# MoE weight splitting: low halves moved from a Pool/Vector pair to Vector alone, with new semaphore accounting

A Trainium2 kernel in raw Bass, reviewed for correctness before it was run.

## The reference

~~~python
import jax
import jax.numpy as jnp
from jax import lax
import numpy as np
D_MODEL = 1024
BATCH = 1
SEQ = 256
DEPTH = 2
GRID_W = 64
CTX_LEN = 256
CHUNK = 128
Q_BLOCK = 128
ROPE_THETA = 10000.0
EPS = 1e-6
A_GROUPS = 4
A_GROUP_DIM = 128
A_WIDTH = A_GROUPS * A_GROUP_DIM
B_HEADS = 4
B_KV_HEADS = 2
B_HEAD_DIM = 128
B_Q_WIDTH = B_HEADS * B_HEAD_DIM
B_KV_WIDTH = B_KV_HEADS * B_HEAD_DIM
AB_IN_WIDTH = 2 * A_WIDTH + B_Q_WIDTH + 2 * B_KV_WIDTH
AB_OUT_WIDTH = A_WIDTH + B_Q_WIDTH
C_HEADS = 8
C_Q_RANK = 384
C_KV_RANK = 256
C_NOPE = 128
C_ROPE = 64
C_V = 128
D_FF = 2816
N_EXPERTS = 8
TOP_K = 2
D_FF_EXPERT = 3584
kernel_name = 'hybrid_gmlp_gqa_mla_moe_diffusion_trunk'
def rms_norm(x, g):
    xf = x.astype(jnp.float32)
    y = xf * lax.rsqrt(jnp.mean(xf * xf, axis=-1, keepdims=True) + EPS)
    return (y * g.astype(jnp.float32)).astype(x.dtype)
def modulate(x, g, shift, scale):
    return rms_norm(x, g) * (1 + scale) + shift
def split_heads(t, n_heads, head_dim):
    return t.reshape(t.shape[:2] + (n_heads, head_dim))
def axial_rope_table(rows, rot_dim):
    n = rows * GRID_W
    row_idx = jnp.repeat(jnp.arange(rows, dtype=jnp.float32), GRID_W)
    col_idx = jnp.tile(jnp.arange(GRID_W, dtype=jnp.float32), rows)
    n_freq = rot_dim // 4
    inv_freq = ROPE_THETA ** (-jnp.arange(n_freq, dtype=jnp.float32) / n_freq)
    ang = jnp.stack([row_idx[:, None] * inv_freq, col_idx[:, None] * inv_freq], axis=1)
    ang = jnp.broadcast_to(ang[:, :, None, :], (n, 2, 2, n_freq)).reshape(n, rot_dim)
    return jnp.cos(ang), jnp.sin(ang)
def apply_rope(x, cos, sin):
    d = x.shape[-1]
    xs = x.reshape(x.shape[:-1] + (2, 2, d // 4))
    rot = jnp.stack([-xs[..., 1, :], xs[..., 0, :]], axis=-2).reshape(x.shape)
    out = x.astype(jnp.float32) * cos[None, :, None, :] + rot.astype(jnp.float32) * sin[None, :, None, :]
    return out.astype(x.dtype)
def block_attention(q, k, v, scale):
    bsz, s, kh, g, dk = q.shape
    nb = s // Q_BLOCK
    qb = jnp.moveaxis(q.reshape(bsz, nb, Q_BLOCK, kh, g, dk), 1, 0)
    def attend(q_blk):
        sc = jnp.einsum('bqhgd,bthd->bhgqt', q_blk, k, preferred_element_type=jnp.float32) * scale
        p = jax.nn.softmax(sc, axis=-1).astype(v.dtype)
        return jnp.einsum('bhgqt,bthd->bqhgd', p, v)
    o = lax.map(attend, qb)
    return jnp.moveaxis(o, 0, 1).reshape(bsz, s, kh, g, v.shape[-1])
def chunk_spatial_gating(u, v, norm_g, ws, bs):
    u = jax.nn.gelu(u)
    v = jax.nn.gelu(v)
    bsz, n, _ = v.shape
    vg = rms_norm(v.reshape(bsz, n, A_GROUPS, A_GROUP_DIM), norm_g.reshape(A_GROUPS, A_GROUP_DIM))
    vc = vg.reshape(bsz, n // CHUNK, CHUNK, A_GROUPS, A_GROUP_DIM)
    mixed = jnp.einsum('gij,bnjgc->bnigc', ws, vc) + bs.T[:, :, None]
    return u * mixed.reshape(bsz, n, A_WIDTH)
def mixer_gmlp_gqa(h_lat, h_ctx, w_in, a_norm_g, a_ws, a_bs, q_norm_g, k_norm_g, w_out, cos, sin, need_ctx):
    bsz, n, _ = h_lat.shape
    cuts = [A_WIDTH, 2 * A_WIDTH, 2 * A_WIDTH + B_Q_WIDTH, 2 * A_WIDTH + B_Q_WIDTH + B_KV_WIDTH]
    group = B_HEADS // B_KV_HEADS
    scale = B_HEAD_DIM ** -0.5
    u_l, v_l, q_l, k_l, val_l = jnp.split(h_lat @ w_in, cuts, axis=-1)
    if need_ctx:
        u_c, v_c, q_c, k_c, val_c = jnp.split(h_ctx @ w_in, cuts, axis=-1)
    else:
        k_c, val_c = jnp.split(h_ctx @ w_in[:, cuts[2]:], [B_KV_WIDTH], axis=-1)
    k_c = rms_norm(split_heads(k_c, B_KV_HEADS, B_HEAD_DIM), k_norm_g)
    val_c = split_heads(val_c, B_KV_HEADS, B_HEAD_DIM)
    k_l = apply_rope(rms_norm(split_heads(k_l, B_KV_HEADS, B_HEAD_DIM), k_norm_g), cos, sin)
    q_l = apply_rope(rms_norm(split_heads(q_l, B_HEADS, B_HEAD_DIM), q_norm_g), cos, sin)
    keys = jnp.concatenate([k_l, k_c], axis=1)
    vals = jnp.concatenate([split_heads(val_l, B_KV_HEADS, B_HEAD_DIM), val_c], axis=1)
    o_l = block_attention(q_l.reshape(bsz, n, B_KV_HEADS, group, B_HEAD_DIM), keys, vals, scale)
    a_l = chunk_spatial_gating(u_l, v_l, a_norm_g, a_ws, a_bs)
    y_l = jnp.concatenate([a_l, o_l.reshape(bsz, n, B_Q_WIDTH)], axis=-1) @ w_out
    if not need_ctx:
        return y_l, None
    nc = h_ctx.shape[1]
    q_c = rms_norm(split_heads(q_c, B_HEADS, B_HEAD_DIM), q_norm_g)
    o_c = block_attention(q_c.reshape(bsz, nc, B_KV_HEADS, group, B_HEAD_DIM), k_c, val_c, scale)
    a_c = chunk_spatial_gating(u_c, v_c, a_norm_g, a_ws, a_bs)
    y_c = jnp.concatenate([a_c, o_c.reshape(bsz, nc, B_Q_WIDTH)], axis=-1) @ w_out
    return y_l, y_c
def mla_keys_values(h, w_dkv, kv_norm_g, w_ukv, cos, sin):
    bsz, n, _ = h.shape
    kv_in = h @ w_dkv
    c_kv = rms_norm(kv_in[..., :C_KV_RANK], kv_norm_g)
    k_rope = kv_in[..., C_KV_RANK:][:, :, None, :]
    if cos is not None:
        k_rope = apply_rope(k_rope, cos, sin)
    kv = (c_kv @ w_ukv).reshape(bsz, n, C_HEADS, C_NOPE + C_V)
    k_nope, v = kv[..., :C_NOPE], kv[..., C_NOPE:]
    k = jnp.concatenate([k_nope, jnp.broadcast_to(k_rope, (bsz, n, C_HEADS, C_ROPE))], axis=-1)
    return k, v
def mla_queries(h, w_dq, q_norm_g, w_uq, cos, sin):
    bsz, n, _ = h.shape
    c_q = rms_norm(h @ w_dq, q_norm_g)
    q = (c_q @ w_uq).reshape(bsz, n, C_HEADS, C_NOPE + C_ROPE)
    q_nope, q_rope = q[..., :C_NOPE], q[..., C_NOPE:]
    if cos is not None:
        q_rope = apply_rope(q_rope, cos, sin)
    return jnp.concatenate([q_nope, q_rope], axis=-1)[:, :, :, None, :]
def mixer_mla(h_lat, h_ctx, w_dq, q_norm_g, w_uq, w_dkv, kv_norm_g, w_ukv, w_o, cos, sin, need_ctx):
    bsz, n, _ = h_lat.shape
    scale = (C_NOPE + C_ROPE) ** -0.5
    k_c, v_c = mla_keys_values(h_ctx, w_dkv, kv_norm_g, w_ukv, None, None)
    k_l, v_l = mla_keys_values(h_lat, w_dkv, kv_norm_g, w_ukv, cos, sin)
    q_l = mla_queries(h_lat, w_dq, q_norm_g, w_uq, cos, sin)
    o_l = block_attention(q_l, jnp.concatenate([k_l, k_c], axis=1), jnp.concatenate([v_l, v_c], axis=1), scale)
    y_l = o_l.reshape(bsz, n, C_HEADS * C_V) @ w_o
    if not need_ctx:
        return y_l, None
    nc = h_ctx.shape[1]
    q_c = mla_queries(h_ctx, w_dq, q_norm_g, w_uq, None, None)
    o_c = block_attention(q_c, k_c, v_c, scale)
    y_c = o_c.reshape(bsz, nc, C_HEADS * C_V) @ w_o
    return y_l, y_c
def swiglu(h, w_in, w_out):
    g, u = jnp.split(h @ w_in, 2, axis=-1)
    return (jax.nn.silu(g) * u) @ w_out
def moe_swiglu(h, router, w_in, w_out):
    logits = jnp.einsum('bnd,de->bne', h, router).astype(jnp.float32)
    top_logit, top_idx = lax.top_k(logits, TOP_K)
    top_w = jax.nn.softmax(top_logit, axis=-1)
    gates = jnp.sum(jax.nn.one_hot(top_idx, N_EXPERTS, dtype=jnp.float32) * top_w[..., None], axis=-2)
    out = jnp.zeros_like(h)
    for e in range(N_EXPERTS):
        out = out + gates[..., e:e + 1].astype(h.dtype) * swiglu(h, w_in[e], w_out[e])
    return out
def setup_inputs(seed: int = 0) -> dict:
    key = jax.random.key(seed)
    keys = iter(jax.random.split(key, 40))
    f32 = jnp.float32
    def normal(shape, scale):
        return jax.random.normal(next(keys), shape, f32) * scale
    def gain(shape):
        return 1.0 + normal(shape, 0.02)
    ne = (DEPTH + 1) // 2
    no = DEPTH // 2
    return {
        'x': normal((BATCH, SEQ, D_MODEL), 1.0),
        'c': normal((BATCH, D_MODEL), 1.0),
        'ctx': normal((BATCH, CTX_LEN, D_MODEL), 1.0),
        'c_ctx': normal((D_MODEL,), 1.0),
        'ada_w': normal((DEPTH, D_MODEL, 6 * D_MODEL), 0.5 * D_MODEL ** -0.5),
        'ada_b': normal((DEPTH, 6 * D_MODEL), 0.02),
        'g_pre_mix': gain((DEPTH, D_MODEL)),
        'g_post_mix': gain((DEPTH, D_MODEL)),
        'g_pre_ffn': gain((DEPTH, D_MODEL)),
        'g_post_ffn': gain((DEPTH, D_MODEL)),
        'ab_w_in': normal((ne, D_MODEL, AB_IN_WIDTH), D_MODEL ** -0.5),
        'a_norm_g': gain((ne, A_WIDTH)),
        'a_ws': normal((ne, A_GROUPS, CHUNK, CHUNK), CHUNK ** -0.5),
        'a_bs': normal((ne, A_GROUPS, CHUNK), 0.02),
        'b_qnorm_g': gain((ne, B_HEAD_DIM)),
        'b_knorm_g': gain((ne, B_HEAD_DIM)),
        'ab_w_out': normal((ne, AB_OUT_WIDTH, D_MODEL), AB_OUT_WIDTH ** -0.5),
        'ffn_w_in': normal((ne, D_MODEL, 2 * D_FF), D_MODEL ** -0.5),
        'ffn_w_out': normal((ne, D_FF, D_MODEL), D_FF ** -0.5),
        'mla_w_dq': normal((no, D_MODEL, C_Q_RANK), D_MODEL ** -0.5),
        'mla_qnorm_g': gain((no, C_Q_RANK)),
        'mla_w_uq': normal((no, C_Q_RANK, C_HEADS * (C_NOPE + C_ROPE)), C_Q_RANK ** -0.5),
        'mla_w_dkv': normal((no, D_MODEL, C_KV_RANK + C_ROPE), D_MODEL ** -0.5),
        'mla_kvnorm_g': gain((no, C_KV_RANK)),
        'mla_w_ukv': normal((no, C_KV_RANK, C_HEADS * (C_NOPE + C_V)), C_KV_RANK ** -0.5),
        'mla_w_o': normal((no, C_HEADS * C_V, D_MODEL), (C_HEADS * C_V) ** -0.5),
        'moe_router': normal((no, D_MODEL, N_EXPERTS), D_MODEL ** -0.5),
        'moe_w_in': normal((no, N_EXPERTS, D_MODEL, 2 * D_FF_EXPERT), D_MODEL ** -0.5),
        'moe_w_out': normal((no, N_EXPERTS, D_FF_EXPERT, D_MODEL), D_FF_EXPERT ** -0.5),
    }
def reference(x, c, ctx, c_ctx, ada_w, ada_b, g_pre_mix, g_post_mix, g_pre_ffn, g_post_ffn,
              ab_w_in, a_norm_g, a_ws, a_bs, b_qnorm_g, b_knorm_g, ab_w_out, ffn_w_in, ffn_w_out,
              mla_w_dq, mla_qnorm_g, mla_w_uq, mla_w_dkv, mla_kvnorm_g, mla_w_ukv, mla_w_o,
              moe_router, moe_w_in, moe_w_out):
    n_ctx = ctx.shape[1]
    rows = x.shape[1] // GRID_W
    cos_b, sin_b = axial_rope_table(rows, B_HEAD_DIM)
    cos_c, sin_c = axial_rope_table(rows, C_ROPE)
    act_lat = jax.nn.silu(c)
    act_ctx = jax.nn.silu(c_ctx)[None, :]
    for layer in range(DEPTH):
        need_ctx = layer < DEPTH - 1
        i = layer // 2
        mod_lat = jnp.split((act_lat @ ada_w[layer] + ada_b[layer])[:, None, :], 6, axis=-1)
        mod_ctx = jnp.split((act_ctx @ ada_w[layer] + ada_b[layer])[:, None, :], 6, axis=-1)
        h_lat = modulate(x, g_pre_mix[layer], mod_lat[0], mod_lat[1])
        h_ctx = modulate(ctx, g_pre_mix[layer], mod_ctx[0], mod_ctx[1])
        if layer % 2 == 0:
            y_lat, y_ctx = mixer_gmlp_gqa(h_lat, h_ctx, ab_w_in[i], a_norm_g[i], a_ws[i], a_bs[i],
                                          b_qnorm_g[i], b_knorm_g[i], ab_w_out[i], cos_b, sin_b, need_ctx)
        else:
            y_lat, y_ctx = mixer_mla(h_lat, h_ctx, mla_w_dq[i], mla_qnorm_g[i], mla_w_uq[i], mla_w_dkv[i],
                                     mla_kvnorm_g[i], mla_w_ukv[i], mla_w_o[i], cos_c, sin_c, need_ctx)
        x = x + mod_lat[2] * rms_norm(y_lat, g_post_mix[layer])
        f_lat = modulate(x, g_pre_ffn[layer], mod_lat[3], mod_lat[4])
        if need_ctx:
            ctx = ctx + mod_ctx[2] * rms_norm(y_ctx, g_post_mix[layer])
            f_ctx = modulate(ctx, g_pre_ffn[layer], mod_ctx[3], mod_ctx[4])
            f_in = jnp.concatenate([f_ctx, f_lat], axis=1)
        else:
            f_in = f_lat
        if layer % 2 == 0:
            f_out = swiglu(f_in, ffn_w_in[i], ffn_w_out[i])
        else:
            f_out = moe_swiglu(f_in, moe_router[i], moe_w_in[i], moe_w_out[i])
        f_out = rms_norm(f_out, g_post_ffn[layer])
        if need_ctx:
            ctx = ctx + mod_ctx[5] * f_out[:, :n_ctx]
            x = x + mod_lat[5] * f_out[:, n_ctx:]
        else:
            x = x + mod_lat[5] * f_out
    return x
_drawn_inputs = setup_inputs
def setup_inputs(seed=0):
    import zlib
    import numpy as np
    out = dict(_drawn_inputs(seed))
    spreads = {}
    factors = {'g_pre_mix': 2.855,
     'g_post_mix': 2.866,
     'g_post_ffn': 5.996,
     'a_norm_g': 3.491,
     'a_bs': 3.044,
     'b_qnorm_g': 8.0,
     'b_knorm_g': 7.067,
     'mla_qnorm_g': 6.852,
     'mla_kvnorm_g': 3.679}
    for name, (base, spread) in spreads.items():
        noise = np.random.default_rng([zlib.crc32(name.encode()), seed]).standard_normal(out[name].shape)
        drawn = base * np.exp(spread * noise) if base else spread * noise
        out[name] = jnp.asarray(drawn.astype(out[name].dtype))
    for name, factor in factors.items():
        out[name] = (out[name] * factor).astype(out[name].dtype)
    return out
~~~

## The kernel before

This version passed the check below.

Parts that the change does not touch are left out, as marked.

~~~python
from contextlib import ExitStack
import numpy as np
import concourse.bass as bass
from concourse import mybir
ALU = mybir.AluOpType
ACT = mybir.ActivationFunctionType
AXX = mybir.AxisListType.X
F32 = mybir.dt.float32
F32R = mybir.dt.float32r
BF16 = mybir.dt.bfloat16
I32 = mybir.dt.int32
U32 = mybir.dt.uint32
P = 128
D = 1024
KD = D // P
SEQ = 256
CTX = 256
NTOK = SEQ + CTX
NB = NTOK // P
LB = SEQ // P
GRID_W = 64
EPS = 1e-6
HD = 128
CROPE = 64
CQ, CKV = 384, 256
D_FF = 2816
NE = 8
D_FFE = 3584
UNIT = 2048
RAW = 6
SPL = 3
FCH = 512
NCH = D_FFE // FCH
TOP = 2
NLATE = 4
VISIT = NCH * 6
KIND = "HLHLHLXL"
RANK = [None, 6, 1, 5, 2, 4, 0, 3]
LEAST = 3
FULLS = [sum(kind in "HX" for kind in KIND[:v]) for v in range(NE + 1)]
LIGHTS = [sum(kind in "XL" for kind in KIND[:v]) for v in range(NE + 1)]
GROUP = {"X": 32, "L": 64}
N_ABIN = [0, 2, 4, 6]
N_ABOUT = 8
N_FIN = 12
N_FOUT = N_FIN + 22
N_MLA = N_FOUT + 11
N_MOE = N_MLA + 13
N_ADA = 48
ADA_AFTER = [2, 2, 2, 2] + [1] * 16 + [0, 0]
ORDER = "a" * 6 + "m" + "a" * 6 + "m" + "aaaam" * 2 + "aaaa" + "m" * 8
ORDER += "".join("mm" + "a" * (ADA_AFTER[2 * j] + ADA_AFTER[2 * j + 1]) for j in range(11)) + "m" * 24
ADA_DONE = [f for f in range(20) if sum(ADA_AFTER[:f + 1]) % 8 == 0]
RAW_M = [u for u, kind in enumerate(ORDER) if kind == "m"]
RAW_A = [u for u, kind in enumerate(ORDER) if kind == "a"]
assert len(RAW_M) == N_MOE and len(RAW_A) == N_ADA
C_ID, C_TRI, C_IOTA = 0, 128, 256
C_CB, C_SB = 512, 768
C_CC, C_SC = 1024, 1152
C_EPS, C_I8 = 1280, 1281
C_D8 = 1289
C_IOL = 1298
C_ST = {"L": 1426, "X": 1490}
C_N = 1522
def constants():
# ... lines 66 to 71 left out
    for kind, g in GROUP.items():
        k[:, C_ST[kind]:C_ST[kind] + g] = np.tile(np.eye(g), (P // g, 1))
# ... lines 74 to 89 left out
def trunk(nc, x, c, ctx, c_ctx, ada_w, ada_b, g_pre_mix, g_post_mix, g_pre_ffn, g_post_ffn,
# ... lines 91 to 94 left out
    with es:
        def sb(name, shape, dt=F32):
            return es.enter_context(nc.sbuf_tensor(name, shape, dt))
        def sem(name):
            return es.enter_context(nc.semaphore(name))
        raw = [sb(f"raw{i}", [P, UNIT]) for i in range(RAW)]
        high = [sb(f"high{i}", [P, UNIT], F32R) for i in range(SPL)]
        low = [sb(f"low{i}", [P, UNIT], F32R) for i in range(SPL)]
        X = sb("X", [P, NB, D])
        ah = sb("ah", [P, KD * NTOK], F32R)
        al = sb("al", [P, KD * NTOK], F32R)
        tmp = sb("tmp", [P, 2 * 512])
        K = sb("K", [P, C_N])
        mixc = sb("mixc", [P, 1280])
        vec = sb("vec", [P, 192])
        modall = sb("modall", [P, 96, 2])
        gcol = sb("gcol", [P, 32])
        grow = sb("grow", [32, P])
        scol = sb("scol", [P, 2, 2, KD, 2])
        sc = sb("sc", [P, 168])
        act2 = sb("act2", [P, KD, 32])
        late = sb("late", [P, 3, NE], I32)
        work = sb("work", [P, 11 * 1024])
        PS = es.enter_context(nc.psum_tensor("PS", [P, 8, 512], F32))
        gg_dram = nc.dram_tensor("gg_scratch", [6, D], F32).ap()
        ident = K[:, C_ID:C_ID + P]
        xn = work[:, 0:LB * D].rearrange("p (b d) -> p b d", b=LB)
        raw_loaded = [sem(f"raw_loaded{i}") for i in range(RAW)]
        high_made = sem("high_made")
        low_made = [sem(f"low_made{i}") for i in range(SPL)]
        unit_used = sem("unit_used")
        ada_used = sem("ada_used")
        def slot(n):
            return RAW_M[n] if n < N_MOE else n + N_ADA
        def raw_free(sp, u, it=0):
            if u < RAW:
                return
            if u - RAW < len(ORDER) and ORDER[u - RAW] == "a":
                sp.wait_ge(ada_used, RAW_A.index(u - RAW) + 1)
            else:
                n = RAW_M.index(u - RAW) if u - RAW < len(ORDER) else u - RAW - N_ADA
                m = makers(n)
                sp.wait_ge(low_made[n % SPL], m * (n // SPL + 1) + it * (2 * m))
        def place(u, src):
            return raw[u % RAW][:, 0:src.shape[1] * src.shape[2]].rearrange("p (a n) -> p a n", a=src.shape[1])
        def load_unit(sp, n, src):
            u = slot(n)
            raw_free(sp, u)
            sp.dma_start(place(u, src), src).then_inc(raw_loaded[u % RAW], 16)
        def expert_unit(sp, v, idx, src):
            u = slot(N_MOE + VISIT * v + idx)
            pv, pi = (v, idx - RAW) if idx >= RAW else (v - 1, VISIT + idx - RAW)
            if pv < 0:
                raw_free(sp, u)
            else:
                if KIND[pv] in "HX":
                    n = N_MOE + VISIT * FULLS[pv] + pi
                    sp.wait_ge(low_made[n % SPL], makers(n) * (n // SPL + 1))
                if KIND[pv] in "XL":
                    sp.wait_ge(s["light_used"], VISIT * LIGHTS[pv] + pi + 1)
            sp.dma_start(place(u, src), src).then_inc(raw_loaded[u % RAW], 16)
        def late_unit(sp, idx, ir, ih, src):
            u = slot(N_MOE + idx)
            n = N_MOE + idx - RAW
            if idx < RAW:
                sp.wait_ge(s["light_used"], VISIT * LIGHTS[NE])
            sp.wait_ge(low_made[n % SPL], makers(n) * (n // SPL + 1) + ih * (2 * makers(n)))
            sp.dma_start(place(u, src), src).then_inc(raw_loaded[u % RAW], 16)
        def load_ada(sp, a):
            u = RAW_A[a]
            layer, g, k = a // 24, a // 8 % 3, a % 8
            raw_free(sp, u)
            sp.dma_start(raw[u % RAW][:, :], ada_w[layer, k * P:(k + 1) * P, g * UNIT:(g + 1) * UNIT]).then_inc(raw_loaded[u % RAW], 16)
        def split_high(act, n, it=(0, 0), width=UNIT):
            u = slot(n)
            act.wait_ge(raw_loaded[u % RAW], 16 * (u // RAW + 1) + it[0] * 16)
            if n >= SPL:
                act.wait_ge(unit_used, n - SPL + 1 + it[1] * 6)
            act.activation(high[n % SPL][:, 0:width], raw[u % RAW][:, 0:width], ACT.Copy).then_inc(high_made, 1)
        def makers(n):
            return 2 if n % SPL == SPL - 1 else 1
        def split_low(eng, n, it, c0, c1):
            eng.wait_ge(high_made, n + 1 + it * 6)
            eng.tensor_tensor(low[n % SPL][:, c0:c1], raw[slot(n) % RAW][:, c0:c1],
                              high[n % SPL][:, c0:c1].bitcast(F32), ALU.subtract).then_inc(low_made[n % SPL], 1)
        def vector_low(dve, n, it=0, width=UNIT):
            split_low(dve, n, it, 0 if makers(n) == 1 else width // 2, width)
        def pool_low(pool, n, it=0, width=UNIT):
            split_low(pool, n, it, 0, width // 2)
        def unit_ready(pe, n, it=0):
            m = makers(n)
            pe.wait_ge(low_made[n % SPL], m * (n // SPL + 1) + it * (2 * m))
        def halves(n, a, width=UNIT):
            return [t[n % SPL][:, 0:width].rearrange("p (a n) -> p a n", a=a) for t in (high, low)]
        def product(pe, o, sh, sl, mh, ml, start, stop):
            pe.matmul(o, sh, mh, start=start, stop=False)
            pe.matmul(o, sh, ml, start=False, stop=False)
            return pe.matmul(o, sl, mh, start=False, stop=stop)
        ahk = ah[:, :].rearrange("p (k t) -> p k t", k=KD)
        alk = al[:, :].rearrange("p (k t) -> p k t", k=KD)
        modv = modall[:, :, :].rearrange("p (l a k) s -> p l a k s", l=2, a=6)
        modc = modv.rearrange("p l (w t) k s -> p l w t k s", w=2)
        rows = [work[:, 8192:8704], mixc[:, 0:512]]
        U = work[:, 4096:6144].rearrange("p (b n) -> p b n", b=NB)
        V = work[:, 6144:8192].rearrange("p (b n) -> p b n", b=NB)
        Q = work[:, 0:2048].rearrange("p (b n) -> p b n", b=NB)
        KV = work[:, 2048:4096].rearrange("p (b n) -> p b n", b=NB)
        qT = work[:, 8192:10240].rearrange("p (h t) -> p h t", h=4)
        kT = work[:, 10240:11264].rearrange("p (h t) -> p h t", h=2)
        HID = work[:, 0:22 * 512].rearrange("p (f t) -> p f t", f=22)
        knT = work[:, 4096:8192].rearrange("p (h t) -> p h t", h=8)
        qnT = work[:, 8192:10240].rearrange("p (h t) -> p h t", h=8)
        krT = work[:, 10240:10752]
        V1 = work[:, 0:4096].rearrange("p (b n) -> p b n", b=NB)
        cqn = work[:, 0:768].rearrange("p (b n) -> p b n", b=2)
        ckvn = work[:, 768:1792].rearrange("p (b n) -> p b n", b=NB)
        kr2 = work[:, 1792:2304].rearrange("p (b n) -> p b n", b=NB)
        qrt = work[:, 2304:3328].rearrange("p (b n) -> p b n", b=2)
        rot = work[:, 4096:5120]
        GG = work[:, 4096:6144].rearrange("p (a n) -> p a n", a=2)
        ACC = work[:, 2048:4096].rearrange("p (b n) -> p b n", b=2)
        GGm = work[:, 4096:5120]
        sg = work[:, 5120:6144].rearrange("p (a n) -> p a n", a=2)
        hh = work[:, 6144:7168].rearrange("p (a n) -> p a n", a=2)
        yg = work[:, 7168:8192]
        SEL = work[:, 8192:8448].rearrange("p (b n) -> p b n", b=2)
        SELT = work[:, 8448:8704]
        RT = work[:, 8704:8768].rearrange("p (k n) -> p k n", k=KD)
# ... lines 223 to 231 left out
        LSEL = mixc[:, 512:768].rearrange("p (b n) -> p b n", b=2)
        LSELT = mixc[:, 768:1024]
# ... lines 234 to 236 left out
        XC = X[:, 2:4, :].rearrange("p b d -> p (b d)")
# ... lines 238 to 246 left out
        for name in """consts_loaded pack_loaded x_loaded mixc_loaded gg_loaded gg_stored
# ... lines 248 to 254 left out
                qr_done qr_copied qr_ready qr_turned qr_moved qn_done qn_moved kv_done kv_moved
                logits_done route1 route_exp mask_made pos_done route_ready
                sel_made gathered selt_done xg_scaled xg_high xg_ready selt_copied
                esilu_made h_made ht_done ht_high ht_ready y_gated scattered acc_made
                light_used lx_gathered lx_ready lg_copied lu_copied lsum_done lsilu_made lh_made
                resid_done resid_pool y_scaled y_done squared mean_made root_made""".split():
            s[name] = sem(name)
        PRE = [(NB, 0, 0), (NB, 0, 1), (NB, 1, 0), (LB, 1, 1)]
        pre = {n: sem(f"pre_{n}") for n in "diag turned scaled act_scaled high low pool_low".split()}
        DIAGS = [sum(p[0] for p in PRE[:i + 1]) for i in range(4)]
        RES = [(NB, 0), (NB, 2), (LB, 4), (LB, 5)]
        NORMS = [0, 2 * NB, 4 * NB, 4 * NB + 2 * LB]
        att = [{n: sem(f"att{i}_{n}") for n in "scored bias exp p turned pt o high low".split()} for i in range(2)]
        SS, MS, RSTD = 0, 4, 8
        YSS, YMS, YRSTD = 80, 84, 88
# ... lines 270 to 272 left out
        SCR = [tmp[:, 0:512], tmp[:, 512:1024], work[:, 6144:6656], work[:, 6656:7168]]
        RDONE = [0, 2, 4, 5]
        YDONE = [0, 3, 6]
# ... lines 276 to 279 left out
        def y_norm(i, b):
            return NORMS[i] + (2 * b - 1 if b and i < 3 else b)
        def x_norm(i, b):
            return NORMS[i] + min(2 * b + 2, 2 * RES[i][0] - 1)
# ... lines 284 to 311 left out
        def low_ready(eng, i, k):
            eng.wait_ge(pre["pool_low" if k % 2 else "low"], KD // 2 * i + k // 2 + 1)
        def pre_low(eng, i, k):
            nb = PRE[i][0]
            m, k0 = pre, KD * i
            eng.wait_ge(m["high"], k0 + k + 1)
            eng.tensor_tensor(alk[:, k, 0:nb * P], SCR[k % 4][:, 0:nb * P],
                              ahk[:, k, 0:nb * P].bitcast(F32), ALU.subtract).then_inc(m["pool_low" if k % 2 else "low"], 1)
        def pre_pool(pool, i):
            for k in range(1, KD, 2):
                pre_low(pool, i, k)
        def pre_dve(dve, link):
            dve.wait_ge(s["squared"], NB)
# ... lines 325 to 356 left out
        def norm_act(act, i, y, ready, between=None):
# ... lines 358 to 365 left out
            for b in range(nb + 1):
                if b == nb - 1 and between:
                    between()
                if b < nb:
                    ready(b)
                    norm(y_norm(i, b), y(b), YSS + b, YMS + b)
                if b and i < 3:
                    x_ready(act, i + 1, b - 1)
                    norm(x_norm(i, b - 1), X[:, b - 1, :], SS + b - 1, MS + b - 1)
# ... lines 375 to 379 left out
        YG = [tmp[:, :], work[:, 6144:7168], work[:, 0:1024]]
        def res_pool(pool, i):
            for b in range(0, RES[i][0], 2):
                pool.wait_ge(s["y_scaled"], RDONE[i] + b // 2 + 1)
                pool.tensor_tensor(X[:, b, :], X[:, b, :], YG[b], ALU.add).then_inc(s["resid_pool"], 1)
        def norm_dve(dve, i, y, gate, link, between=None):
            nb = RES[i][0]
# ... lines 387 to 391 left out
            for b in range(nb + 1):
                if b == nb - 1 and between:
                    between()
                if b < nb:
# ... lines 396 to 402 left out
                    else:
                        link(ins)
                        dve.tensor_tensor(X[:, b, :], X[:, b, :], YG[1], ALU.add).then_inc(s["resid_done"], 1)
                        if b == 1 and nb > LB:
                            dve.wait_ge(s["resid_done"], RDONE[i] + 1)
                if b and i < 3:
                    norm(x_norm(i, b - 1), SS + b - 1, MS + b - 1, RSTD + b - 1)
                    dve.tensor_scalar(diag[:, (b - 1) * P:b * P], ident, sc[:, RSTD + b - 1:RSTD + b], None,
# ... lines 411 to 413 left out
        PB = [work[:, 4096:5120], XC[:, 0:1024]]
        PT = [[work[:, 6144:7168], work[:, 7168:8192]], [tmp[:, :], mixc[:, 0:1024]]]
        qrT = XC[:, 1024:2048].rearrange("p (h t) -> p h t", h=4)
        ATT = [dict(n=16, scale=HD ** -0.5), dict(n=16, scale=(HD + CROPE) ** -0.5)]
        MX, NBI, SUM, REC = 16, 32, 48, 64
        BETWEEN = [9, 11, 13]
        def att_keys(a, i):
            return (0, NTOK) if a == 1 or i < 8 else (SEQ, CTX)
        def att_pe(pe, a):
# ... lines 423 to 457 left out
            for i in range(n + 3):
                if i < n:
                    scores(i)
                if 2 <= i < n + 2:
                    turn(i - 2)
                if i >= 3 and (i - 3) % 2 == 1:
                    values((i - 3) // 2)
        def att_out(a, h, t):
# ... lines 466 to 468 left out
        def att_act(act, a, between=None):
# ... lines 470 to 491 left out
            for i in range(n + 3):
                if i < n:
                    exp(i)
                if 2 <= i < n + 2:
                    copy(i - 2)
                if i >= 3 and (i - 3) % 2 == 1:
                    upper((i - 3) // 2)
                if between and i in BETWEEN:
                    between(BETWEEN.index(i))
        def att_dve(dve, a, link, between=None):
# ... lines 502 to 519 left out
            for i in range(n + 3):
                if i < n:
                    peak(i)
                if 1 <= i < n + 1:
                    norm(i - 1)
                if i >= 3 and (i - 3) % 2 == 1:
                    lower((i - 3) // 2)
                if between and i in BETWEEN:
                    between(BETWEEN.index(i))
        def rows_copy(dve, g, bank):
# ... lines 530 to 543 left out
        MLA_W = [4 * CQ] * 2 + [4 * (CKV + CROPE)] * 2 + [1536] * 3 + [2048] * 2 + [2048] * 4
# ... lines 545 to 556 left out
        def counts(v, h, i=0):
            return v * NCH + i * 2, h * NCH + i * 2
        def late_expert(eng, j):
            return (eng.value_load(late[0:1, 0, bass.ds(j, 1)], min_val=0, max_val=NE),
                    eng.value_load(late[0:1, 1, bass.ds(j, 1)], min_val=0, max_val=NE - 1))
        U0 = N_MOE
        UC = N_MOE + 4
        block = es.enter_context(nc.Block())
        @block.sync
        def _(sp):
# ... lines 567 to 620 left out
            def late_visit(v, h, e):
# ... lines 622 to 629 left out
                up(0, 0, 0)
                with sp.Fori(0, 3) as i:
                    for j in range(2):
                        up(4 + 6 * j, i * 2, i * 1024 + (j + 1) * FCH)
                        down(8 + 6 * j, i * 2, i * 8 + j * 4)
                down(VISIT - 2, 0, 24)
            visit(0, 0)
            sp.wait_ge(s["route_ready"], 1)
            for v in range(1, NE):
                visit(v, ranked_expert(sp, RANK[v]))
            with sp.Fori(0, NLATE) as j:
                some, e = late_expert(sp, j)
                with sp.If(some > 0):
                    late_visit(j + NE, j + FULLS[NE], e)
            for b in range(LB):
                sp.wait_ge(s["resid_done" if b % 2 else "resid_pool"], 6)
                sp.dma_start(out[0, b * P:(b + 1) * P, :], X[:, b, :]).then_inc(s["out_stored"], 16)
            sp.wait_ge(s["out_stored"], 16 * LB)
        @block.gpsimd
        def _(pool):
            def unit(n):
                if n % SPL == SPL - 1:
                    pool_low(pool, n, 0, MLA_W[n - N_MLA] if N_MLA <= n < N_MOE else UNIT)
            pre_pool(pool, 0)
            for n in range(N_FIN + 2):
                unit(n)
            res_pool(pool, 0)
            pre_pool(pool, 1)
            for n in range(N_FIN + 2, N_MLA + 2):
                unit(n)
            res_pool(pool, 1)
            pre_pool(pool, 2)
            for n in range(N_MLA + 2, N_MOE):
                unit(n)
            res_pool(pool, 2)
            pre_pool(pool, 3)
            pool.memset(zero16, 0.0)
            pool.memset(ACC, 0.0).then_inc(s["acc_made"], 1)
            first = next(n for n in range(N_MOE, N_MOE + 3) if n % SPL == SPL - 1)
            with pool.Fori(0, FULLS[NE] * NCH) as i:
                pool_low(pool, first, i)
                pool_low(pool, first + 3, i)
            pool.wait_ge(s["route_ready"], 1)
            with pool.Fori(0, NLATE) as j:
                some, e = late_expert(pool, j)
                with pool.If(some > 0):
                    with pool.Fori(0, NCH) as i:
                        pool_low(pool, first, (j + FULLS[NE]) * NCH + i)
                        pool_low(pool, first + 3, (j + FULLS[NE]) * NCH + i)
            res_pool(pool, 3)
        @block.scalar
        def _(act):
            for b, src in enumerate((x[0], ctx[0])):
                act.dma_start(X[:, 2 * b:2 * b + 2, :], src.rearrange("(b p) d -> p b d", p=P)).then_inc(s["x_loaded"], 16)
            act.dma_start(anb, a_norm_g[0].partition_broadcast(P)).then_inc(s["mixc_loaded"], 16)
            act.dma_start(qgb, b_qnorm_g[0].partition_broadcast(P)).then_inc(s["mixc_loaded"], 16)
            act.dma_start(kgb, b_knorm_g[0].partition_broadcast(P)).then_inc(s["mixc_loaded"], 16)
            act.dma_start(work[:, 10240:10752].rearrange("p (g i) -> p g i", g=4),
                          a_ws[0].rearrange("g i j -> i g j")).then_inc(s["mixc_loaded"], 16)
            act.wait_ge(s["pack_turned"], 1)
            act.wait_ge(s["act_zeroed"], 1)
            act.activation(act2[:, :, 0:2].rearrange("p k s -> p s k"), PS[:, 7, 0:16].rearrange("p (s k) -> p s k", s=2),
                           ACT.Silu).then_inc(s["act_ready"], 1)
            pre_act(act)
            split_high(act, 0)
            pre_act_chunks(act, 0)
            ahead = 1
            for ch in range(4):
                end = N_ABIN[ch] + 2
                for n in range(ahead, min(end + 2, N_ABOUT)):
                    split_high(act, n)
                ahead = max(ahead, min(end + 2, N_ABOUT))
                if ch >= 2:
                    act.wait_ge(s["gn_ms"], ch - 1)
                    act.activation(sc[:, 96:112], sc[:, 96:112], ACT.Sqrt).then_inc(s["gn_root"], 1)
                act.wait_ge(unit_used, end)
                for b in range(NB):
                    src = PS[:, (ch % 2) * 4 + b, :]
                    if ch < 2:
                        act.activation((U, V)[ch][:, b, :], src, ACT.Gelu_apprx_tanh).then_inc(s["gelu_made"], 1)
                    else:
                        act.activation((Q, KV)[ch - 2][:, b, :], src, ACT.Copy).then_inc(s[("q_copied", "kv_copied")[ch - 2]], 1)
# ... lines 712 to 817 left out
            def tokens(h, hf):
                act.wait_ge(s["xg_scaled"], h * 2 + hf + 1)
                act.activation(xgh[:, 4 * hf:4 * hf + 4, :].rearrange("p k t -> p (k t)"),
                               tmp[:, hf * 512:(hf + 1) * 512], ACT.Copy).then_inc(s["xg_high"], 1)
            def silu(n, ih, par):
                act.wait_ge(unit_used, n + ih * 6)
                act.activation(sg[:, par, :], PS[:, 0, :], ACT.Silu).then_inc(s["esilu_made"], 1)
            def turned(count, par):
# ... lines 826 to 834 left out
            def visit(v, h, l, kind, nxt):
                it = counts(v, h)
                split_high(act, U0 + 3, it)
                silu(U0 + 2, it[1], 0)
                if kind == "X":
                    light_gate(kind, l, 0)
                def body(n, i, j):
# ... lines 842 to 852 left out
                    split_high(act, n + 5, c)
                with act.Fori(0, 3) as i:
                    for j in range(2):
                        body(UC + 6 * j, i, j)
                split_high(act, UC + 36, it)
                split_high(act, UC + 37, it)
                after = counts(v + 1, h + 1)
                if nxt in ("H", "X"):
                    split_high(act, U0, after)
                turned(it[1] + NCH, 0)
                if kind == "X":
                    light_silu(kind, l, NCH - 1)
# ... lines 865 to 869 left out
            def light_visit(v, l, h, nxt):
                light_gate("L", l, 0)
                with act.Fori(0, NCH - 1) as i:
                    light_silu("L", l, i)
                    light_gate("L", l, i + 1)
# ... lines 875 to 885 left out
            for v in range(NE):
                if KIND[v] == "L":
                    light_visit(v, LIGHTS[v], FULLS[v], (KIND + " ")[v + 1])
                else:
                    visit(v, FULLS[v], LIGHTS[v], KIND[v], (KIND + " ")[v + 1])
            act.wait_ge(s["route_ready"], 1)
            with act.Fori(0, NLATE) as j:
                some, e = late_expert(act, j)
                v, h = j + NE, j + FULLS[NE]
                with act.If(some > 0):
                    for n in range(U0, U0 + 3):
                        split_high(act, n, counts(v, h))
                    for hf in range(2):
                        tokens(h, hf)
                    visit(v, h, 0, "H", None)
            norm_act(act, 3, lambda b: ACC[:, b, :], lambda b: act.wait_ge(s["acc_made"], NE + NLATE + 1))
        @block.vector
        def _(dve):
# ... lines 904 to 1121 left out
            LOG, BEST, IDX, OH, SUMS, LATE = 0, 16, 192, 208, 34, 36
# ... lines 1123 to 1141 left out
            link(last)
            dve.tensor_tensor(tab[:, 1, :, :], first, second, ALU.add).then_inc(s["mask_made"], 1)
            for b in range(LB):
                dve.tensor_scalar(xn[:, b, :], X[:, b, :], sc[:, RSTD + b:RSTD + b + 1], None, ALU.mult)
# ... lines 1146 to 1159 left out
            def rank_experts():
# ... lines 1161 to 1174 left out
                link(dve.tensor_scalar(key, top, -1.0, float(NE), ALU.mult, ALU.add))
                dve.tensor_scalar(late[:, 1, :], key, float(NE - 1), None, ALU.min).then_inc(s["route_ready"], 1)
            def low_units(n, it, js):
                for j in js:
                    vector_low(dve, n + j, it)
            def hidden(count, n, ih, par):
                dve.wait_ge(s["esilu_made"], count)
                dve.wait_ge(unit_used, n + ih * 6)
                dve.tensor_tensor(hh[:, par, :], sg[:, par, :], PS[:, 1, :], ALU.mult).then_inc(s["h_made"], 1)
            def turned(count, par):
# ... lines 1185 to 1221 left out
            def accumulate(w):
                dve.wait_ge(s["scattered"], w + 1)
                dve.wait_ge(s["acc_made"], w + 1)
                dve.tensor_tensor(ACC.rearrange("p b n -> p (b n)"), ACC.rearrange("p b n -> p (b n)"),
                                  PS[:, 2:6, :].rearrange("p a n -> p (a n)"), ALU.add).then_inc(s["acc_made"], 1)
            def turned_select(kind, v):
                dve.wait_ge(s["selt_done"], v + 1)
# ... lines 1229 to 1235 left out
            def gated(kind, v, h, l):
                if kind in "HX":
                    dve.wait_ge(unit_used, N_MOE + VISIT + h * VISIT)
                if kind in "XL":
                    dve.wait_ge(s["light_used"], VISIT + l * VISIT)
# ... lines 1241 to 1318 left out
            rank_experts()
            dve.wait_ge(s["route_ready"], 1)
            for v in range(NE):
                nxt = KIND[v + 1] if v < NE - 1 else ""
# ... lines 1323 to 1328 left out
            with dve.Fori(0, NLATE) as j:
# ... lines 1330 to 1334 left out
                with dve.Else():
                    dve.sem_inc(s["acc_made"], 1)
            dve.wait_ge(s["acc_made"], NE + NLATE + 1)
            norm_dve(dve, 3, lambda b: ACC[:, b, :], lambda b: GGm, link)
        @block.tensor
        def _(pe):
# ... lines 1341 to 1370 left out
            for ch in range(4):
                for kh in range(2):
# ... lines 1373 to 1375 left out
                    for b in range(NB):
# ... lines 1377 to 1397 left out
                        if ch == 1 and (kh, b) == (0, 3):
                            ada(19, 3)
                        if ch in (1, 2) and (kh, b) == (0, 0):
                            ada_turn(ch, 6 if ch == 1 else 2)
            pe.wait_ge(s["vn_ready"], 1)
# ... lines 1403 to 1434 left out
            pe.wait_ge(s["cat_low"], 4)
            def row_products(o, wh, wl, a_h, a_l, first, final):
                for hf in range(2):
                    last = product(pe, PS[:, o + hf, :], a_h, a_l, wh[:, hf * 512:(hf + 1) * 512], wl[:, hf * 512:(hf + 1) * 512],
                                   first, final)
                return last
            def about_block(j, b):
# ... lines 1442 to 1463 left out
            for f in range(22):
                j = f % 2
                for gu in range(2):
                    n = N_FIN + f - j + gu
                    if j == 0:
                        unit_ready(pe, n)
                    if gu == 0 and f >= 2:
                        pe.wait_ge(s["hid_made"], f - 1)
                    wh, wl = (t[:, :, j * P:(j + 1) * P] for t in halves(n, KD))
# ... lines 1473 to 1511 left out
            for j in range(4):
# ... lines 1513 to 1518 left out
                for b in range(LB if j < 2 else NB):
                    for k in range(4):
                        kk = 4 * (j % 2) + k
                        if j < 2 and b == 0:
                            low_ready(pe, 2, kk)
                        last = product(pe, PS[:, b if j < 2 else 2 + b, 0:w], ahk[:, kk, b * P:(b + 1) * P],
# ... lines 1525 to 1629 left out
            def turn(count, par):
# ... lines 1631 to 1633 left out
                last.then_inc(s["ht_done"], 1)
            def up(n, ih, parts=(0, 1), extra=None):
                for gu in parts:
                    for kh in range(2):
                        u = n + 2 * gu + kh
                        unit_ready(pe, u, ih)
                        wh, wl = halves(u, 4)
                        for k in range(4):
# ... lines 1642 to 1645 left out
                        if extra:
                            extra(gu, kh)
            def down(n, ih, count, par, extra=None):
                pe.wait_ge(s["ht_ready"], count)
                for j in range(2):
                    unit_ready(pe, n + j, ih)
                    wh, wl = halves(n + j, 2)
                    for k in range(2):
# ... lines 1654 to 1664 left out
            def light_raw(kind, v, idx, a, chunks=0):
                u = slot(N_MOE + idx)
                if kind == "L":
                    pe.wait_ge(raw_loaded[u % RAW], 16 * (u // RAW + 1) + (v * NCH + chunks) * 16)
                return raw[u % RAW][:, :].rearrange("p (a n) -> p a n", a=a)
            def light_up_unit(kind, v, l, idx, chunks, gu, kh, wait=True):
                g = GROUP[kind]
                w = light_raw(kind, v, idx, 4, chunks)
                if kind == "X" and kh == 0 and wait:
                    if gu == 0:
                        pe.wait_ge(s["lu_copied"], l * NCH + chunks)
# ... lines 1676 to 1743 left out
            def visit(v, h, l, kind, nxt):
                ih = h * NCH
                pe.wait_ge(s["xg_ready"], h * 2 + 2)
                if kind == "X":
                    pe.wait_ge(s["lx_ready"], l + 1)
                up(U0, ih, (0,))
                if nxt and v:
                    scatter(v - 1, KIND[v - 1])
                for bank in (6, 7):
                    zeroed(bank)
                up(U0, ih, (1,))
                pe.wait_ge(s["acc_made"], v + 1)
                last = turn_select(SEL, 5)
                if kind == "X":
                    last = turn_select(LSEL, 4)
                last.then_inc(s["selt_done"], 1)
                if kind == "X":
# ... lines 1761 to 1764 left out
                    pe.wait_ge(s["selt_copied"], v + 1)
                with pe.Fori(0, 3) as i:
                    for j in range(2):
                        c = ih + i * 2
                        turn(c + j + 1, j)
                        if kind == "X":
# ... lines 1771 to 1777 left out
                if nxt in ("H", "X"):
                    gather(v + 1, h + 1, (0,))
                turn(ih + NCH, 0)
                if kind == "X":
                    light_sums(kind, l * NCH + NCH)
# ... lines 1783 to 1786 left out
                if kind == "X":
                    pe.wait_ge(s["lh_made"], l * NCH + NCH)
                    down(UC + 36, ih, ih + NCH, 0, lambda q: light_down_unit(kind, v, VISIT - 2 + q, 0, q))
                else:
                    down(UC + 36, ih, ih + NCH, 0)
                if not nxt:
                    scatter(v, kind)
            def light_visit(v, l, h, nxt):
                def ups(idx, chunks, parts=(0, 1)):
                    for gu in parts:
                        for kh in range(2):
                            light_up_unit("L", v, l, idx + 2 * gu + kh, chunks, gu, kh)
                def downs(idx, chunks):
                    for q in range(2):
                        light_down_unit("L", v, idx + q, chunks, q)
                pe.wait_ge(s["lx_ready"], l + 1)
                ups(0, 0, (0,))
                scatter(v - 1, KIND[v - 1])
                zeroed(6)
                ups(0, 0, (1,))
                pe.wait_ge(s["acc_made"], v + 1)
                turn_select(LSEL, 5).then_inc(s["selt_done"], 1)
                with pe.Fori(0, NCH - 1) as i:
                    light_sums("L", l * NCH + 1 + i)
                    ups(4, i)
                    pe.wait_ge(s["lh_made"], l * NCH + 1 + i)
                    downs(8, i)
                if nxt in ("H", "X"):
                    gather(v + 1, h)
                if nxt in ("X", "L"):
                    light_gather(nxt, v + 1)
                light_sums("L", l * NCH + NCH)
                pe.wait_ge(s["lh_made"], l * NCH + NCH)
                downs(VISIT - 2, 0)
            gather(0, 0)
            for v in range(NE):
                nxt = (KIND + " ")[v + 1].strip()
                if KIND[v] == "L":
                    light_visit(v, LIGHTS[v], FULLS[v], nxt)
                else:
                    visit(v, FULLS[v], LIGHTS[v], KIND[v], nxt)
            scatter(NE - 1, KIND[NE - 1])
            pe.wait_ge(s["route_ready"], 1)
            with pe.Fori(0, NLATE) as j:
                some, e = late_expert(pe, j)
                v, h = j + NE, j + FULLS[NE]
                with pe.If(some > 0):
                    gather(v, h)
                    visit(v, h, 0, "H", "")
_INS = ['x', 'c', 'ctx', 'c_ctx', 'ada_w', 'ada_b', 'g_pre_mix', 'g_post_mix', 'g_pre_ffn', 'g_post_ffn',
        'ab_w_in', 'a_norm_g', 'a_ws', 'a_bs', 'b_qnorm_g', 'b_knorm_g', 'ab_w_out', 'ffn_w_in', 'ffn_w_out',
        'mla_w_dq', 'mla_qnorm_g', 'mla_w_uq', 'mla_w_dkv', 'mla_kvnorm_g', 'mla_w_ukv', 'mla_w_o',
        'moe_router', 'moe_w_in', 'moe_w_out']
def kernel(**inputs):
    import concourse.bacc as _bacc
    from concourse.bass_utils import run_bass_kernel_spmd as _run
    nc = _bacc.Bacc("TRN2", target_bir_lowering=False, num_devices=1)
    arrays, args = {}, []
    for name in _INS + ["consts"]:
        a = np.ascontiguousarray(constants() if name == "consts" else inputs[name])
        arrays[f"in_{name}_dram"] = a
        args.append(nc.dram_tensor(f"in_{name}_dram", a.shape, mybir.dt.from_np(a.dtype), kind="ExternalInput").ap())
    args.append(nc.dram_tensor("out_0_dram", (1, SEQ, D), F32, kind="ExternalOutput").ap())
    trunk(nc, *args)
    r = _run(nc, [arrays], core_ids=[0])
    return r.results[0]["out_0_dram"]
~~~

## The change

From the first MoE unit on, the Vector engine makes the whole low part of every weight unit, so the Pool engine drops out of the expert loops. Dense-layer units whose index is 2 modulo 3 keep their two makers. A new helper `lows(n)` sums the increments each `low_made` semaphore should hold after unit `n`, and every producer-side and consumer-side wait uses it. The tensor engine gets an explicit wait on `acc_made`, because it no longer learns through `low_made` that Pool has finished its memsets.

~~~diff
--- before.py
+++ after.py
@@ -132,10 +132,9 @@
             if u - RAW < len(ORDER) and ORDER[u - RAW] == "a":
                 sp.wait_ge(ada_used, RAW_A.index(u - RAW) + 1)
             else:
                 n = RAW_M.index(u - RAW) if u - RAW < len(ORDER) else u - RAW - N_ADA
-                m = makers(n)
-                sp.wait_ge(low_made[n % SPL], m * (n // SPL + 1) + it * (2 * m))
+                sp.wait_ge(low_made[n % SPL], lows(n))
         def place(u, src):
             return raw[u % RAW][:, 0:src.shape[1] * src.shape[2]].rearrange("p (a n) -> p a n", a=src.shape[1])
         def load_unit(sp, n, src):
             u = slot(n)
@@ -148,18 +147,18 @@
                 raw_free(sp, u)
             else:
                 if KIND[pv] in "HX":
                     n = N_MOE + VISIT * FULLS[pv] + pi
-                    sp.wait_ge(low_made[n % SPL], makers(n) * (n // SPL + 1))
+                    sp.wait_ge(low_made[n % SPL], lows(n))
                 if KIND[pv] in "XL":
                     sp.wait_ge(s["light_used"], VISIT * LIGHTS[pv] + pi + 1)
             sp.dma_start(place(u, src), src).then_inc(raw_loaded[u % RAW], 16)
         def late_unit(sp, idx, ir, ih, src):
             u = slot(N_MOE + idx)
             n = N_MOE + idx - RAW
             if idx < RAW:
                 sp.wait_ge(s["light_used"], VISIT * LIGHTS[NE])
-            sp.wait_ge(low_made[n % SPL], makers(n) * (n // SPL + 1) + ih * (2 * makers(n)))
+            sp.wait_ge(low_made[n % SPL], lows(n) + ih * 2)
             sp.dma_start(place(u, src), src).then_inc(raw_loaded[u % RAW], 16)
         def load_ada(sp, a):
             u = RAW_A[a]
             layer, g, k = a // 24, a // 8 % 3, a % 8
@@ -171,9 +170,11 @@
             if n >= SPL:
                 act.wait_ge(unit_used, n - SPL + 1 + it[1] * 6)
             act.activation(high[n % SPL][:, 0:width], raw[u % RAW][:, 0:width], ACT.Copy).then_inc(high_made, 1)
         def makers(n):
-            return 2 if n % SPL == SPL - 1 else 1
+            return 2 if n % SPL == SPL - 1 and n < N_MOE else 1
+        def lows(n):
+            return sum(makers(q) for q in range(n % SPL, n + 1, SPL))
         def split_low(eng, n, it, c0, c1):
             eng.wait_ge(high_made, n + 1 + it * 6)
             eng.tensor_tensor(low[n % SPL][:, c0:c1], raw[slot(n) % RAW][:, c0:c1],
                               high[n % SPL][:, c0:c1].bitcast(F32), ALU.subtract).then_inc(low_made[n % SPL], 1)
@@ -181,10 +182,9 @@
             split_low(dve, n, it, 0 if makers(n) == 1 else width // 2, width)
         def pool_low(pool, n, it=0, width=UNIT):
             split_low(pool, n, it, 0, width // 2)
         def unit_ready(pe, n, it=0):
-            m = makers(n)
-            pe.wait_ge(low_made[n % SPL], m * (n // SPL + 1) + it * (2 * m))
+            pe.wait_ge(low_made[n % SPL], lows(n) + it * 2)
         def halves(n, a, width=UNIT):
             return [t[n % SPL][:, 0:width].rearrange("p (a n) -> p a n", a=a) for t in (high, low)]
         def product(pe, o, sh, sl, mh, ml, start, stop):
             pe.matmul(o, sh, mh, start=start, stop=False)
@@ -664,19 +664,8 @@
             res_pool(pool, 2)
             pre_pool(pool, 3)
             pool.memset(zero16, 0.0)
             pool.memset(ACC, 0.0).then_inc(s["acc_made"], 1)
-            first = next(n for n in range(N_MOE, N_MOE + 3) if n % SPL == SPL - 1)
-            with pool.Fori(0, FULLS[NE] * NCH) as i:
-                pool_low(pool, first, i)
-                pool_low(pool, first + 3, i)
-            pool.wait_ge(s["route_ready"], 1)
-            with pool.Fori(0, NLATE) as j:
-                some, e = late_expert(pool, j)
-                with pool.If(some > 0):
-                    with pool.Fori(0, NCH) as i:
-                        pool_low(pool, first, (j + FULLS[NE]) * NCH + i)
-                        pool_low(pool, first + 3, (j + FULLS[NE]) * NCH + i)
             res_pool(pool, 3)
         @block.scalar
         def _(act):
             for b, src in enumerate((x[0], ctx[0])):
@@ -1817,8 +1806,9 @@
                     light_gather(nxt, v + 1)
                 light_sums("L", l * NCH + NCH)
                 pe.wait_ge(s["lh_made"], l * NCH + NCH)
                 downs(VISIT - 2, 0)
+            pe.wait_ge(s["acc_made"], 1)
             gather(0, 0)
             for v in range(NE):
                 nxt = (KIND + " ")[v + 1].strip()
                 if KIND[v] == "L":
~~~

## The check

The check is the build for the chip, then a run in the instruction-level simulator with its race detector on. The run must end, and the outputs must be finite and agree with the reference within bounds. The ways it can end:

A. it passes
B. a data race: two accesses to the same memory (SBUF, PSUM or DRAM) that nothing orders, a PSUM bank conflict among them
C. a semaphore race: a wait that different increments can meet, or an increment or clear that is not ordered with a wait and can change what the wait sees
D. deadlock or hang: instructions wait on each other for ever, whether the build finds the cycle, the simulator stops, or the run times out
E. NaN or inf turns up in an output or on the way
F. wrong values: finite, but they differ from the reference by more than the check allows
G. a read of memory that was never written or still holds another tile's data, or an access out of bounds
H. the build refuses the kernel: no space, an operand or instruction that the hardware rules do not allow, or a check of the builder such as low-precision accumulation
I. the chip stops the program with an error

## The review, before the run

**Constants.** `N_MOE` is 12+22+11+13 = 58 and `VISIT` is 42. Full visits number `FULLS[8]` = 4 and light ones `LIGHTS[8]` = 5. Residue 2 is the only one whose accounting changes.

**Counts of `low_made[2]`.** Units 2, 5, …, 56 are 19 units with two makers, so `lows(56)` = 38. Unit 59 has one maker, so `lows(59)` = 39. Each group of six MoE units then adds two increments. `unit_ready` waits `lows(n) + it * 2` with n ≥ 58 inside the MoE, which is exact for any trip. Before unit 58 the sum equals the old formula.

**Both halves of `low`.** `vector_low` starts at column 0 when `makers(n) == 1`, so Vector writes all 2048 columns from unit 59 on. Pool's `unit(n)` calls stop at `N_MOE`, so no unit is made twice or half made.

**Hand-over at unit 59.** Vector overwrites columns that Pool wrote for unit 56. `split_low` waits for `high_made`. ACT's `split_high` waited for `unit_used` of unit 56, and PE had waited for 38 increments, which includes Pool's share. The chain is closed.

**Raw slots, fixed visits.** `expert_unit` uses static unit numbers with `lows(n)`, which is exact. For v = 0, `raw_free` maps u − RAW = 100..105 to n = 52..57, also exact. After a light visit the wait is on `light_used`, as before.

**Raw slots, late visits: the place that deserves the least trust.** `late_unit` waits `lows(n) + ih * 2` with `n = N_MOE + idx - RAW`, so n can be below 58.
- For idx 4, n = 56 and the wait is 38 + 2·ih. The true count after unit 56 + 6·ih is the same.
- For idx 1, n = 53 and the wait is 36 + 2·ih. The true count after unit 53 + 6·ih is 37 + 2·ih, because the first step passes unit 56, which still counts two.
- The wait is one short. It is met by the low part three units earlier.

The effect depends on the trip.
- At j = 0, ih = 28. The previous user of the slot belongs to light visit 7, which `wait_ge(s["light_used"], VISIT * LIGHTS[NE])` covers. The older splits were awaited before visit 7's own loads. This is harmless.
- At j ≥ 1, the DMA can overwrite unit 37 of the preceding late visit before ACT and Vector have read it. That would be a race on `raw`.

The body runs only under `sp.If(some > 0)`, so the fault needs at least two overflowing experts. 256 tokens choosing two experts each give 512 assignments, 64 per expert on average. The light visits hold 64 tokens each for ranks 3 to 6, the H visits hold a full tile, and the X visit adds 32 to the heaviest. For two late visits, typically both the fourth and fifth ranked of seven experts must exceed 64. The layout looks sized so that late visits are rare.

**`zero16` and `ACC`.** PE used to be ordered after the memsets through Pool's `low_made` increments. The new `pe.wait_ge(s["acc_made"], 1)` precedes `gather(0, 0)` and every `zeroed(bank)`. The increment sits on the ACC memset, which follows the `zero16` memset on Pool. Each Pool core finishes its share of the first before the second, so the increment covers both.

**Deadlock.** Pool reaches the memsets after `res_pool(pool, 2)` and `pre_pool(pool, 3)`. Those need only work that PE issues before `gather(0, 0)`. Vector's instruction order is unchanged, so no new cycle appears. Pool then parks at `res_pool(pool, 3)`, and `resid_pool` still totals 2+2+1+1 = 6.

**Other ordering lost with Pool.** Pool's last reads of `SCR` and writes of `alk` come before the memset that raises `acc_made`. PE waits for that before the gather whose result Vector puts in `tmp`.

**Numerics and build.** The subtraction is the same on either engine. Wait values stay small: 94 after the fixed visits and 150 at most.

Chances: A 0.80, B 0.13, C 0.01, D 0.02, E 0.005, F 0.015, G 0.005, H 0.01, I 0.005

Forecast: A

## The result

The version passed the check.

## An earlier try

An earlier version of this change failed with a data race:

~~~text
RaceCondition: Single-core race (core 0)
READ(work) without proper synchronization with prior op WRITE(work) which is Pool instruction #46, but this READ is only synchronized with Pool instructions through #45.
Prior Instruction I-2538 :  PL Memset out=[dt.bfloat16@work_set+18432:[[22528, 128], [1, 512]]] mode=Const constant=0 
Current Instruction I-10376 :  PE Matmult out=[dt.float32@PS_set+3072:[[4096, 128], [1, 512]]] in=[dt.bfloat16@work_set+18432:[[22528, 128], [1, 512]], dt.bfloat16@work_set+18432:[[22528, 128], [1, 128]]] start_tensor_calc=True stop_tensor_calc=True tile_size=(128, 128) tile_position=(0, 0) 
~~~

From that version to this one:

~~~diff
--- before.py
+++ after.py
@@ -1801,18 +1801,19 @@
                     pe.wait_ge(s["lh_made"], l * NCH + 1 + i)
                     downs(8, i)
                 if nxt in ("H", "X"):
                     gather(v + 1, h)
                 if nxt in ("X", "L"):
                     light_gather(nxt, v + 1)
                 light_sums("L", l * NCH + NCH)
                 pe.wait_ge(s["lh_made"], l * NCH + NCH)
                 downs(VISIT - 2, 0)
+            pe.wait_ge(s["acc_made"], 1)
             gather(0, 0)
             for v in range(NE):
                 nxt = (KIND + " ")[v + 1].strip()
                 if KIND[v] == "L":
                     light_visit(v, LIGHTS[v], FULLS[v], nxt)
                 else:
                     visit(v, FULLS[v], LIGHTS[v], KIND[v], nxt)
             scatter(NE - 1, KIND[NE - 1])
             pe.wait_ge(s["route_ready"], 1)
~~~

## Which parts matter

Each of these was run through the same check:

- the change without its part at lines 136 to 137 (from `m = makers(n)`) of the kernel before: passed the check
- the change without its part at lines 152 to 152 (from `sp.wait_ge(low_made[n % SPL], makers(n) * (n // SPL + 1))`) of the kernel before: failed with a data race ("RaceCondition: Single-core race (core 0) / WRITE(raw5) without proper synchronization with prior op READ(raw5) which is Activation instruction #383, but this WRITE is only synchronized with Activation instructions through #382. The current op is SDMA packets on HWDGE queue of SP (qSPDynamicHW) engines 0,1,2,3,4,5,6,7,8,9,10,11,12,13,14,15 (#124 on engine 0). / Prior Instruction I-3479 : ACT Activation wait:S[unit_used]>=57 out=[dt.float32r@high2_set:[[2048, 128], [1, 2048]]] in=[dt.float32@raw5_set:[[2048, 128], [1, 2048]], 0, 1, 0] func=ActivationFuncti")
- the change without its part at lines 161 to 161 (from `sp.wait_ge(low_made[n % SPL], makers(n) * (n // SPL + 1) + ih * (2 * m`) of the kernel before: passed the check

## Why

**The new counts.** Only residue 2 changes. Units 2, 5, …, 56 are 19 units with two increments each, so `low_made[2]` stands at 38 after unit 56. Unit 59 brings it to 39, and each further group of six units adds two. `pe.wait_ge(low_made[n % SPL], lows(n) + it * 2)` follows that count exactly for every n from 58 on. `makers(n) == 1` also makes `vector_low` start at column 0, so Vector covers the columns Pool used to write.

**Raw slots in the fixed visits.** `sp.wait_ge(low_made[n % SPL], lows(n))` in `expert_unit` keeps a DMA from overwriting a slot that is still being split. The run without this part failed, and the numbers explain it. With the new `makers`, the old expression gives 1·(59 // 3 + 1) = 20 for unit 59, while the count is already 38 before that unit.

The wait was therefore met long before. The message names an Activation that waits `S[unit_used]>=57`, reads `raw5` and writes `high2`. That is `split_high` of unit 59 in the first visit: 59 − 3 + 1 = 57, and slot 107 modulo 6 is 5. The old formula is still right for residue 1, where unit 58 gives 20, so the DMA was ordered only through the preceding Activation.

**`raw_free`.** The run without this part passed, as the arithmetic predicts. Its n never exceeds 57, because slots 106 to 111 look back to 100 to 105. Below 58 the old formula and `lows(n)` agree. The edit there keeps one formula in use and is not needed for correctness.

**The zero operand.** Before the change, `up(U0, ih, (0,))` made PE wait for unit 59's low part. Pool made half of it after `pool.memset(zero16, 0.0)`, so that wait also ordered the memset. Removing Pool from the loop removed this side effect.

The earlier try shows the result: a matmul into `PS_set+3072`, which is bank 6, read the zeros and was ordered with Pool only through #45, while the memset is #46. `pe.wait_ge(s["acc_made"], 1)` before `gather(0, 0)` restores the order. The increment sits on the next Pool instruction, `pool.memset(ACC, 0.0)`, and the detector accepted it for both memsets. That wait is the only difference between the failing try and this version.

**Late visits.** `late_unit` waits `lows(n) + ih * 2`. For idx 1, n is 53 and the wait is 36 + 2·ih, but the previous user of the slot leaves 37 + 2·ih. The wait is one short. At j = 0 the `light_used` wait covers the slot. From j = 1 on, nothing printed holds the load back until unit 37 of the preceding late visit has been split.

The run without the `late_unit` part bears on this. With the new `makers`, the old expression for idx 1 is 36 + 4·ih. If `ih` starts at `h * NCH` = 28, as `counts` has it on other engines, that is 148. The count after the fixed visits is 38 + 2·28 = 94, so one late visit would have hung. The run passed, so on the checked inputs the late body most likely did not run at all.

**Not settled.** The lines of `late_visit` that pass `ih` are left out, so the start value is inferred. Whether inputs with two late visits would race is not run. If the late body did not run, the pass says nothing about how it behaves.

## On a chip

The pass leaves the late-expert branch open for a chip run: by the code's arithmetic, the idx 1 wait is one short from the second late visit on, and no run shown is known to have exercised it. That one `acc_made` increment covers both Pool memsets rests on the Trainium skill's "GPSIMD Engine Reference", by which each core finishes its share of an instruction before starting the next and an instruction completes only when all eight cores are done.

## The review in hindsight

The forecast was right. Two steps decided it. One was the count of `low_made[2]`, 38 then 39 then two per group. The other was noticing that PE "used to be ordered after the memsets through Pool's `low_made` increments", with the new `acc_made` wait replacing that. The earlier try confirms the second, and the run without the `expert_unit` part confirms that the exact count matters.

The review also found the wait that is one short in `late_unit`, and worked out that it is harmless at j = 0 and a race from j ≥ 1. It kept A because "The layout looks sized so that late visits are rare". That is a guess about routing, which no printed line settles. The later run without the `late_unit` part supports it: 148 could not have been reached from 94, given the inferred start of `ih`.

## What to carry to other kernels

When an engine leaves a loop, list everything its semaphore increments ordered besides their stated purpose; here the old `low_made` wait also protected a memset by the same engine, and without a replacement wait the detector reported a race. When the increments per item change partway through a sequence, check every count against a running sum on both sides of the switch: the fixed-visit wait left with the old form was met far too early. A running sum with a per-trip step added, as in `late_unit`, also needs this check where its base unit lies before the switch. The simulator run covers only the branches the inputs take, so count the waits inside conditional bodies by hand.
